# A change to a kernel

A Trainium2 kernel in Tile. Each change is traced through the code before it is run; then its result is given, and at the end why.

## The inputs

From the reference program:

~~~python
D_MODEL = 1024
BATCH = 1
SEQ = 512
DEPTH = 1
CHUNK = 64
Q_BLOCK = 128
HEAD_DIM = 64
H_DIFF = 4
H_FOX = 6
H_CHUNK = 6
N_PREV_CHUNKS = 8
REL_CLIP = 128
D_FF = 2816
CONV_WIDTH = 3
PLE_DIM = 256
EPS = 1e-6
NEG_INF = -1e30
W_DIFF = H_DIFF * HEAD_DIM
W_FOX = H_FOX * HEAD_DIM
W_CHUNK = H_CHUNK * HEAD_DIM
MIX_WIDTH = W_DIFF + W_FOX + W_CHUNK
IN_SIZES = (W_DIFF,) * 5 + (W_FOX,) * 3 + (H_FOX,) + (W_CHUNK,) * 3
IN_COLS = sum(IN_SIZES)
IN_SPLITS = tuple(int(c) for c in np.cumsum(IN_SIZES)[:-1])
ALIBI_SLOPES = tuple(2.0 ** (-8.0 * (h + 1) / H_DIFF) for h in range(H_DIFF))
kernel_name = "hymba_style_chunk_causal_hybrid_block"
_drawn_inputs = setup_inputs
def setup_inputs(seed: int = 0) -> dict:
    key = jax.random.key(seed)
    ks = jax.random.split(key, 20)
    f32 = jnp.float32
    nrm = lambda k, shape, s: jax.random.normal(k, shape, f32) * s
    gain = lambda k, shape: 1.0 + 0.05 * jax.random.normal(k, shape, f32)
    return {
        "x": jax.random.normal(ks[0], (BATCH, SEQ, D_MODEL), f32),
        "p": jax.random.normal(ks[1], (DEPTH, BATCH, SEQ, PLE_DIM), f32),
        "ln_mix": gain(ks[2], (DEPTH, D_MODEL)),
        "w_in": nrm(ks[3], (DEPTH, D_MODEL, IN_COLS), D_MODEL ** -0.5),
        "qk_gain": gain(ks[4], (DEPTH, 6, HEAD_DIM)),
        "lam_params": nrm(ks[5], (DEPTH, 4, HEAD_DIM), 0.1),
        "subln_gain": gain(ks[6], (DEPTH, HEAD_DIM)),
        "fgate_bias": jax.random.uniform(ks[7], (DEPTH, H_FOX), f32, 1.0, 4.0),
        "rel_bias": nrm(ks[8], (DEPTH, H_CHUNK, 2 * REL_CLIP + 1), 0.1),
        "w_out": nrm(ks[9], (DEPTH, MIX_WIDTH, D_MODEL), MIX_WIDTH ** -0.5),
        "ln_ffn": gain(ks[10], (DEPTH, D_MODEL)),
        "w_up": nrm(ks[11], (DEPTH, D_MODEL, 2 * D_FF), D_MODEL ** -0.5),
        "conv_w": nrm(ks[12], (DEPTH, CONV_WIDTH, 2 * D_FF), CONV_WIDTH ** -0.5),
        "conv_b": nrm(ks[13], (DEPTH, 2 * D_FF), 0.02),
        "w_down": nrm(ks[14], (DEPTH, D_FF, D_MODEL), D_FF ** -0.5),
        "ln_ple": gain(ks[15], (DEPTH, D_MODEL)),
        "w_ple_gate": nrm(ks[16], (DEPTH, D_MODEL, D_MODEL), D_MODEL ** -0.5),
        "w_ple_proj": nrm(ks[17], (DEPTH, PLE_DIM, D_MODEL), PLE_DIM ** -0.5),
    }
def setup_inputs(seed=0):
    import zlib
    import numpy as np
    out = dict(_drawn_inputs(seed))
    spreads = {}
    factors = {'subln_gain': 2.674, 'rel_bias': 8.0, 'conv_b': 4.475, 'ln_ple': 21.549}
    for name, (base, spread) in spreads.items():
        noise = np.random.default_rng([zlib.crc32(name.encode()), seed]).standard_normal(out[name].shape)
        drawn = base * np.exp(spread * noise) if base else spread * noise
        out[name] = __import__('jax').numpy.asarray(drawn.astype(out[name].dtype))
    for name, factor in factors.items():
        out[name] = (out[name] * factor).astype(out[name].dtype)
    return out
~~~

## The kernel

This version passes the check below.

~~~python
from contextlib import ExitStack
import concourse.bass as bass
import concourse.tile as tile
from concourse import mybir
from concourse.masks import make_identity
from concourse._compat import with_exitstack
F32 = mybir.dt.float32
F32R = mybir.dt.float32r
BF16 = mybir.dt.bfloat16
AF = mybir.ActivationFunctionType
ALU = mybir.AluOpType
AX = mybir.AxisListType
P = 128
D = 1024
S = 512
NT = S // P
KD = D // P
HD = 64
FF = 2816
NF = FF // P
PLE = 256
EPS = 1e-6
NEG = -1e30
CLIP = 128
NREL = 2 * CLIP + 1
LAM0 = 0.2
SLOPES = [2.0 ** (-8.0 * (h + 1) / 4) for h in range(4)]
IN_COLS = 3590
@with_exitstack
def kernel_body(ctx: ExitStack, tc: tile.TileContext, x, p, ln_mix, w_in, qk_gain,
                             lam_params, subln_gain, fgate_bias, rel_bias, w_out, ln_ffn, w_up,
                             conv_w, conv_b, w_down, ln_ple, w_ple_gate, w_ple_proj, out):
    nc = tc.nc
    x = x[0]
    p = p[0, 0]
    out = out[0]
    w_in, w_out, w_up, w_down = w_in[0], w_out[0], w_up[0], w_down[0]
    w_ple_gate, w_ple_proj = w_ple_gate[0], w_ple_proj[0]
    def f32(ap):
        return ap.bitcast(F32)
    cp = ctx.enter_context(tc.tile_pool(name="cp", bufs=1))
    dp = ctx.enter_context(tc.tile_pool(name="dp", bufs=1, space=bass.MemoryType.DRAM))
    ps = ctx.enter_context(tc.tile_pool(name="ps", bufs=1, space=bass.MemoryType.PSUM))
    def bank(tag, name):
        return ps.tile([P, 512], F32, tag=tag, bufs={"z": 2, "s": 2, "t": 3, "o": 1}[tag], name=name)
    Th = [cp.tile([P, 4, S], F32R, tag=f"Th{g}", name=f"Th{g}") for g in range(2)]
    Tl = [cp.tile([P, 4, S], F32R, tag=f"Tl{g}", name=f"Tl{g}") for g in range(2)]
    ident = cp.tile([P, P], F32, tag="ident", name="ident")
    make_identity(nc, ident)
    nhalf = cp.tile([P, 8], F32, tag="nhalf", name="nhalf")
    nc.vector.memset(nhalf, -0.5)
    onec = cp.tile([P, 1], F32, tag="onec", name="onec")
    nc.vector.memset(onec, 1.0)
    rstd = cp.tile([P, NT, 4], F32, tag="rstd", name="rstd")
    nc.scalar.preload_act_table_set("natural_log_exp_and_others")
    cols0 = cp.tile([P, 96], F32, tag="cols0", name="cols0")
    cols1 = cp.tile([P, 96], F32, tag="cols1", name="cols1")
    def load_gain(pool, tag, bufs, vec, name):
        g = pool.tile([P, D], F32, tag=tag, bufs=bufs, name=name)
        nc.sync.dma_start(out=g, in_=bass.AP(vec.tensor, vec.offset, [[0, P], [1, D]]))
        return g
    pi_cm = tc.tile_pool(name="pi", bufs=1)
    pi = pi_cm.__enter__()
    W = {"pool": pi, "n": 768, "raw": 3, "hi": 7, "lo": 7}
    def load_w(src_fn, n, name):
        wp, we = W["pool"], W["n"]
        raw = wp.tile([P, we], F32, tag="wraw", bufs=W["raw"], name=f"{name}_r")
        for dst, src in src_fn(raw):
            nc.sync.dma_start(out=dst, in_=src)
        hi = wp.tile([P, we], F32R, tag="whi", bufs=W["hi"], name=f"{name}_h")
        lo = wp.tile([P, we], F32R, tag="wlo", bufs=W["lo"], name=f"{name}_l")
        nc.scalar.copy(hi[:, :n], raw[:, :n])
        nc.vector.tensor_tensor(out=lo[:, :n], in0=raw[:, :n], in1=f32(hi[:, :n]), op=ALU.subtract)
        return hi, lo
    def load_rect(w, k0, nk, c0, ncol, name):
        rows = w[k0 * P : (k0 + nk) * P, c0 : c0 + ncol].rearrange("(k p) c -> p k c", p=P)
        def fn(raw):
            return [(raw[:, : nk * ncol].rearrange("p (k c) -> p k c", k=nk), rows)]
        hi, lo = load_w(fn, nk * ncol, name)
        v = lambda t: t[:, : nk * ncol].rearrange("p (k c) -> p k c", k=nk)
        return v(hi), v(lo)
    def mm3(acc, ah, al, bh, bl, first, last):
        nc.tensor.matmul(acc, ah, bh, start=first, stop=False)
        nc.tensor.matmul(acc, ah, bl, start=False, stop=False)
        nc.tensor.matmul(acc, al, bh, start=False, stop=last)
    def token_stats(t, src, junk):
        r = rstd[:, t, :]
        nc.scalar.activation(junk, src, AF.Square, accum_out=r[:, 0:1])
        nc.gpsimd.tensor_scalar(r[:, 1:2], r[:, 0:1], 1.0 / D, EPS, ALU.mult, ALU.add)
        nc.gpsimd.tensor_tensor(out=r[:, 2:3], in0=r[:, 1:2], in1=nhalf[:, 0:1], op=ALU.pow)
        nc.gpsimd.tensor_scalar(r[:, 3:4], r[:, 2:3], r[:, 2:3], 1.0 / HD, ALU.mult, ALU.mult)
    def norm_tile(t, src, gain, name, scaled, tmp):
        if scaled:
            token_stats(t, src, tmp(BF16, 2, f"{name}_sq{t}"))
        for g in range(2):
            hn = tmp(F32, 1, f"{name}_hn{t}_{g}")
            c = slice(g * S, (g + 1) * S)
            if scaled:
                nc.vector.scalar_tensor_tensor(hn, src[:, c], rstd[:, t, 2:3], gain[:, c], ALU.mult, ALU.mult)
            else:
                nc.vector.tensor_tensor(out=hn, in0=src[:, c], in1=gain[:, c], op=ALU.mult)
            pt = bank("t", f"{name}_t{t}_{g}")
            for k in range(4):
                nc.tensor.transpose(pt[:, k * P : (k + 1) * P], hn[:, k * P : (k + 1) * P], ident)
            v = pt.rearrange("p (k c) -> p k c", k=4)
            dh = Th[g][:, :, t * P : (t + 1) * P]
            dl = Tl[g][:, :, t * P : (t + 1) * P]
            nc.scalar.copy(dh, v)
            nc.vector.tensor_tensor(out=dl, in0=v, in1=f32(dh), op=ALU.subtract)
        if not scaled:
            token_stats(t, src, tmp(BF16, 2, f"{name}_sq{t}"))
    def tcol(T, k, t):
        return T[k // 4][:, k % 4, t * P : (t + 1) * P]
    p1 = tc.tile_pool(name="p1", bufs=1, side="right")
    ap = p1.__enter__()
    def in_w(c0, stride, ngrp, extra, name):
        n = ngrp * P + extra
        res = []
        for kk in range(KD // 2):
            def fn(raw):
                v = raw[:, : 2 * n].rearrange("p (k c) -> p k c", k=2)
                o = []
                for k in range(2):
                    src = bass.AP(w_in.tensor, w_in.offset + (2 * kk + k) * P * IN_COLS + c0,
                                  [[IN_COLS, P], [stride, ngrp], [1, P]])
                    o.append((v[:, k, 0 : ngrp * P].rearrange("p (g c) -> p g c", g=ngrp), src))
                if extra:
                    src = bass.AP(w_in.tensor, w_in.offset + 2 * kk * P * IN_COLS + 2432,
                                  [[IN_COLS, P], [P * IN_COLS, 2], [1, 6]])
                    o.append((v[:, :, ngrp * P : n], src))
                return o
            hi, lo = load_w(fn, 2 * n, f"{name}_{kk}")
            v = lambda t: t[:, : 2 * n].rearrange("p (k c) -> p k c", k=2)
            res.append((v(hi), v(lo)))
        return res, n
    def load_x(t):
        xt = ap.tile([P, D], F32, tag="o", bufs=4, name=f"x{t}")
        nc.sync.dma_start(out=xt, in_=x[t * P : (t + 1) * P, :])
        return xt
    xs = [load_x(0)]
    g_mix = load_gain(ap, "zn", 2, ln_mix[0], "g_mix")
    first_w = in_w(0, 512, 3, 0, "A0")
    for t in range(1, NT):
        xs.append(load_x(t))
    for t in range(NT):
        norm_tile(t, xs[t], g_mix, "n1", False,
                  lambda dt, m, n: ap.tile([P, S * m], dt, tag="opair", bufs=5, name=n))
    rows0 = ap.tile([P, P], F32, tag="e0", bufs=2, name="rows0")
    rows1 = ap.tile([P, P], F32, tag="e0", bufs=2, name="rows1")
    nc.gpsimd.memset(rows0, 0.0)
    nc.gpsimd.memset(rows1, 0.0)
    for j in range(2):
        nc.sync.dma_start(out=rows0[0:6, j * HD : (j + 1) * HD], in_=qk_gain[0])
        nc.sync.dma_start(out=rows0[6:7, j * HD : (j + 1) * HD], in_=subln_gain)
    nc.sync.dma_start(out=rows0[8:52, :], in_=conv_w[0, 0].rearrange("(f p) -> f p", p=P))
    nc.sync.dma_start(out=rows0[52:96, :], in_=conv_w[0, 1].rearrange("(f p) -> f p", p=P))
    nc.sync.dma_start(out=rows1[8:52, :], in_=conv_w[0, 2].rearrange("(f p) -> f p", p=P))
    nc.sync.dma_start(out=rows1[52:96, :], in_=conv_b[0].rearrange("(f p) -> f p", p=P))
    fgb = ap.tile([P, 6], F32, tag="fgb", name="fgb")
    nc.sync.dma_start(out=fgb, in_=bass.AP(fgate_bias.tensor, fgate_bias.offset, [[0, P], [1, 6]]))
    lam_t = ap.tile([P, 4, HD], F32, tag="e1", bufs=2, name="lam_t")
    nc.sync.dma_start(out=lam_t, in_=bass.AP(lam_params.tensor, lam_params.offset, [[0, P], [HD, 4], [1, HD]]))
    relt = ap.tile([6, NREL], F32, tag="e1", bufs=2, name="relt")
    nc.sync.dma_start(out=relt, in_=rel_bias[0])
    pc = bank("t", "pc")
    nc.tensor.transpose(pc[:, 0:P], rows0, ident)
    nc.tensor.transpose(pc[:, P : 2 * P], rows1, ident)
    nc.vector.tensor_copy(cols0, pc[:, 0:96])
    nc.vector.tensor_copy(cols1, pc[:, P : P + 96])
    gq = cp.tile([P, 8], F32, tag="gq", name="gq")
    nc.gpsimd.tensor_scalar(gq[:, 0:6], cols0[:, 0:6], HD ** -0.5, 1.0, ALU.mult, ALU.mult)
    nc.gpsimd.tensor_scalar(gq[:, 6:7], cols0[:, 6:7], 1.0 - LAM0, 1.0, ALU.mult, ALU.mult)
    lam_p = ap.tile([P, 2, HD], F32, tag="e0", bufs=2, name="lam_p")
    nc.vector.tensor_tensor(out=lam_p[:, 0, :], in0=lam_t[:, 0, :], in1=lam_t[:, 1, :], op=ALU.mult)
    nc.vector.tensor_tensor(out=lam_p[:, 1, :], in0=lam_t[:, 2, :], in1=lam_t[:, 3, :], op=ALU.mult)
    lam_s = ap.tile([P, 4], F32, tag="lams", name="lam_s")
    nc.vector.tensor_reduce(out=lam_s[:, 0:2], in_=lam_p, axis=AX.X, op=ALU.add)
    nc.scalar.activation(lam_s[:, 2:4], lam_s[:, 0:2], AF.Exp)
    nlam = ap.tile([P, 1], F32, tag="nlam", name="nlam")
    nc.vector.tensor_tensor(out=nlam, in0=lam_s[:, 3:4], in1=lam_s[:, 2:3], op=ALU.subtract)
    nc.gpsimd.tensor_scalar(nlam, nlam, -LAM0, 1.0, ALU.add, ALU.mult)
    EU = 640
    ec = ap.tile([6, EU - NREL], F32, tag="e2", bufs=2, name="ec")
    nc.vector.memset(ec, 0.0)
    nc.vector.tensor_scalar(ec, ec, relt[:, NREL - 1 : NREL], 1.0, ALU.add, ALU.mult)
    er = ap.tile([6, NREL], F32, tag="e2", bufs=2, name="er")
    rev = bass.AP(relt.tensor, relt.offset + NREL - 1, [relt.ap[0], [-1, NREL]])
    nc.vector.tensor_copy(er, rev)
    rel_d = dp.tile([6, EU], F32, tag="rel_d", name="rel_d")
    nc.sync.dma_start(out=rel_d[:, : EU - NREL], in_=ec)
    nc.sync.dma_start(out=rel_d[:, EU - NREL :], in_=er)
    rel_x = dp.tile([6, P, EU], F32, tag="rel_x", name="rel_x")
    nc.sync.dma_start(out=rel_x, in_=bass.AP(rel_d.tensor, rel_d.offset, [[EU, 6], [0, P], [1, EU]]))
    dist = ap.tile([P, S], F32, tag="fbias", bufs=3, name="dist")
    nc.gpsimd.iota(dist, [[-1, S]], base=384, channel_multiplier=1, allow_small_or_imprecise_dtypes=True)
    nc.vector.scalar_tensor_tensor(dist, dist, -1.0, dist, ALU.mult, ALU.max)
    bones = ap.tile([P, P], F32, tag="bones", name="bones")
    nc.gpsimd.memset(bones, 0.0)
    nc.gpsimd.memset(bones[0:HD, 0:HD], 1.0)
    nc.gpsimd.memset(bones[HD:P, HD:P], 1.0)
    fg = ap.tile([P, NT, P], F32, tag="fbias", bufs=3, name="fg")
    nc.vector.memset(fg, 0.0)
    def qk_zn(z, zn, t, name):
        sq = ap.tile([P, 2 * P], F32, tag="sq", bufs=1, name=f"{name}_sq{t}")
        nc.scalar.activation(sq, z[:, 0 : 2 * P], AF.Square)
        rs = ap.tile([P, 8], F32, tag="rs", bufs=3, name=f"{name}_rs{t}")
        nc.vector.tensor_reduce(out=rs[:, 0:4], in_=sq.rearrange("p (g c) -> p g c", c=HD), axis=AX.X, op=ALU.add)
        nc.gpsimd.tensor_scalar(rs[:, 0:4], rs[:, 0:4], rstd[:, t, 3:4], EPS, ALU.mult, ALU.add)
        nc.gpsimd.tensor_tensor(out=rs[:, 4:8], in0=rs[:, 0:4], in1=nhalf[:, 0:4], op=ALU.pow)
        nc.gpsimd.tensor_scalar(rs[:, 4:8], rs[:, 4:8], rstd[:, t, 2:3], 1.0, ALU.mult, ALU.mult)
        nc.vector.tensor_tensor(out=zn[:, t, :].rearrange("p (g c) -> p g c", c=HD),
                                in0=z[:, 0 : 2 * P].rearrange("p (g c) -> p g c", c=HD),
                                in1=rs[:, 4:8].unsqueeze(2).broadcast_to([P, 4, HD]), op=ALU.mult)
    def split_cols(zn, j, g, name):
        pt = bank("t", f"{name}_p")
        for t in range(NT):
            nc.tensor.transpose(pt[:, t * P : (t + 1) * P], zn[:, t, j * P : (j + 1) * P], ident)
        th = ap.tile([P, S], F32R, tag="qkh", bufs=6, name=f"{name}_h")
        tl = ap.tile([P, S], F32R, tag="qkl", bufs=6, name=f"{name}_l")
        nc.scalar.activation(th, pt, AF.Identity, scale=g)
        nc.vector.scalar_tensor_tensor(tl, pt, g, f32(th), ALU.mult, ALU.subtract)
        return th, tl
    def project(ws, n, t, acc):
        for k in range(KD):
            wh, wl = ws[k // 2]
            mm3(acc[:, :n], tcol(Th, k, t), tcol(Tl, k, t), wh[:, k % 2, :], wl[:, k % 2, :], k == 0, k == KD - 1)
    def in_pair(kind, i):
        name = f"{kind}{i}"
        if kind == "A":
            ws, n = first_w if i == 0 else in_w(i * P, 512, 3, 0, name)
        elif kind == "B":
            ws, n = in_w(1280 + i * P, 384, 3, 0, name)
        else:
            ws, n = in_w(2438 + i * P, 384, 3, 0, name)
        gi = {"A": 0, "B": 2, "C": 4}[kind]
        V = ap.tile([P, NT, 2 * P], F32R, tag="V", bufs=3, name=f"{name}_V")
        zn = ap.tile([P, NT, 2 * P], F32, tag="zn", bufs=2, name=f"{name}_zn")
        for t in range(NT):
            z = bank("z", f"{name}_z{t}")
            project(ws, n, t, z)
            vh = bass.AP(V.tensor, V[:, t, :].offset, [V.ap[0], [192, 2], [1, HD]])
            zv = z[:, 2 * P : 3 * P].rearrange("p (g c) -> p g c", c=HD)
            nc.scalar.activation(vh, zv, AF.Copy, scale=rstd[:, t, 2:3])
            nc.vector.scalar_tensor_tensor(V[:, t, HD : HD + P].rearrange("p (g c) -> p g c", c=HD), zv,
                                           rstd[:, t, 2:3], f32(vh), ALU.mult, ALU.subtract)
            qk_zn(z, zn, t, name)
        maps = [split_cols(zn, 0, gq[:, gi : gi + 1], f"{name}_q")
                + split_cols(zn, 1, cols0[:, gi + 1 : gi + 2], f"{name}_k")]
        if kind == "A":
            extra = 6 if i == 0 else 0
            ws, n = in_w(256 + i * P, 512, 2, extra, name + "b")
            zn = ap.tile([P, NT, 2 * P], F32, tag="zn", bufs=2, name=f"{name}_znb")
            for t in range(NT):
                z = bank("z", f"{name}_zb{t}")
                project(ws, n, t, z)
                if extra:
                    nc.vector.scalar_tensor_tensor(fg[:, t, 0:6], z[:, 2 * P : 2 * P + 6], rstd[:, t, 2:3], fgb,
                                                   ALU.mult, ALU.add)
                qk_zn(z, zn, t, name + "b")
            maps.append(split_cols(zn, 0, gq[:, 0:1], f"{name}_q2")
                        + split_cols(zn, 1, cols0[:, 1:2], f"{name}_k2"))
        return maps, V
    fk_d = dp.tile([6, S], F32, tag="fk_d", name="fk_d")
    fq = ap.tile([P, NT, 8], F32, tag="fq", name="fq")
    def forget_cumsum():
        xv = fg[:, :, 0:6]
        fa = ap.tile([P, NT, 6], F32, tag="fa", name="fa")
        nc.vector.scalar_tensor_tensor(fa, xv, -1.0, xv, ALU.mult, ALU.max)
        nc.scalar.activation(fa, fa, AF.Exp, scale=-1.0)
        nc.scalar.activation(fa, fa, AF.Ln, bias=onec)
        nc.vector.scalar_tensor_tensor(xv, xv, 0.0, fa, ALU.min, ALU.subtract)
        pf = bank("t", "pf")
        for t in range(NT):
            nc.tensor.transpose(pf[:, t * P : (t + 1) * P], fg[:, t, :], ident)
        fs = ap.tile([P, S], F32, tag="bias", bufs=3, name="fs")
        ones = ap.tile([P, S], F32, tag="bias", bufs=3, name="f_ones")
        nc.gpsimd.memset(ones, 1.0)
        nc.vector.tensor_tensor_scan(fs, ones, pf, 0.0, ALU.mult, ALU.add)
        nc.sync.dma_start(out=fk_d, in_=fs[0:6, :])
        pq = bank("t", "pq")
        for t in range(NT):
            nc.tensor.transpose(pq[:, t * P : (t + 1) * P], fs[:, t * P : (t + 1) * P], ident)
        nc.vector.tensor_copy(fq[:, :, 0:6], pq.rearrange("p (t c) -> p t c", t=NT)[:, :, 0:6])
    ptc = [[ap.tile([P, S], F32R, tag=f"ptc{a}{b}", name=f"ptc{a}{b}") for b in range(2)] for a in range(1)]
    for a in range(1):
        for b in range(2):
            nc.scalar.activation(ptc[a][b][:, 0:P], ident, AF.Copy, scale=0.0)
    head_no = [0]
    def head_bias(kind, hd):
        tb = ap.tile([P, S], F32, tag="bias", bufs=3, name=f"bias_{kind}{hd}")
        if kind == "A":
            nc.gpsimd.tensor_scalar(tb, dist, -SLOPES[hd], 1.0, ALU.mult, ALU.mult)
        elif kind == "C":
            src = bass.AP(rel_x.tensor, rel_x[hd].offset + P - 1, [[EU - 1, P], [1, S]])
            nc.sync.dma_start(out=tb, in_=src)
        else:
            nc.sync.dma_start(out=tb, in_=bass.AP(fk_d.tensor, fk_d[hd : hd + 1, :].offset, [[0, P], [1, S]]))
        if kind != "B":
            nc.gpsimd.memset(tb[0:HD, S - HD : S], NEG)
            return lambda qb: tb[:, S - (qb + 1) * P : S]
        def get(qb):
            L = (qb + 1) * P
            fb = ap.tile([P, S], F32, tag="fbias", bufs=3, name=f"fb_{hd}_{qb}")
            nc.gpsimd.tensor_scalar(fb[:, :L], tb[:, :L], -1.0, fq[:, qb, hd : hd + 1], ALU.mult, ALU.add)
            nc.gpsimd.affine_select(fb[:, qb * P : L], fb[:, qb * P : L], pattern=[[-1, P]],
                                    compare_op=ALU.is_ge, fill=NEG, base=0, channel_multiplier=1)
            return fb[:, :L]
        return get
    def softmax_map(m, base, qb, bias, name):
        L = (qb + 1) * P
        N = max(L, 256)
        qh, ql, kh, kl = (t[base : base + HD, :] for t in m)
        q0 = qb * P
        sp = bank("s", f"{name}_s")
        nc.tensor.matmul(sp[:, :N], qh[:, q0 : q0 + P], kh[:, :N], start=True, stop=False)
        nc.tensor.matmul(sp[:, :N], qh[:, q0 : q0 + P], kl[:, :N], start=False, stop=False)
        nc.tensor.matmul(sp[:, :N], ql[:, q0 : q0 + P], kh[:, :N], start=False, stop=True)
        e = ap.tile([P, L], F32, tag=f"e{qb}", bufs=2, name=f"{name}_e")
        st = ap.tile([P, 4], F32, tag="st", bufs=8, name=f"{name}_st")
        nc.vector.tensor_tensor_reduce(out=e, in0=sp[:, :L], in1=bias, scale=-1.0, scalar=3.0e38,
                                       op0=ALU.add, op1=ALU.min, accum_out=st[:, 0:1])
        nc.scalar.activation(e, e, AF.Exp, scale=-1.0, bias=st[:, 0:1], accum_out=st[:, 1:2])
        nc.vector.reciprocal(st[:, 2:3], st[:, 1:2])
        return e, st
    def attention(kind, i, maps, V):
        name = f"{kind}{i}"
        opair = ap.tile([P, S], F32, tag="opair", bufs=5, name=f"{name}_o")
        for hh in range(2):
            base = hh * HD
            hd = 2 * i + hh
            bias = head_bias(kind, hd)
            probs = []
            for qb in range(NT):
                L = (qb + 1) * P
                bq = bias(qb)
                e, st = softmax_map(maps[0], base, qb, bq, f"{name}_{hh}_{qb}")
                if kind == "A":
                    e2, st2 = softmax_map(maps[1], base, qb, bq, f"{name}_{hh}_{qb}b")
                    nc.gpsimd.tensor_scalar(e2, e2, st2[:, 2:3], nlam, ALU.mult, ALU.mult)
                    nc.vector.scalar_tensor_tensor(e, e, st[:, 2:3], e2, ALU.mult, ALU.add)
                else:
                    nc.gpsimd.tensor_scalar(e, e, st[:, 2:3], 1.0, ALU.mult, ALU.mult)
                probs.append(e)
            tiles = []
            cz = ptc[head_no[0] % len(ptc)]
            head_no[0] += 1
            for kb in range(2):
                n = (NT - kb) * P
                pt = bank("t", f"{name}_{hh}_pt{kb}")
                for qb in range(kb, NT):
                    nc.tensor.transpose(pt[:, (qb - kb) * P : (qb - kb + 1) * P], probs[qb][:, kb * P : (kb + 1) * P], ident)
                th = ap.tile([P, S], F32R, tag="pth", bufs=3, name=f"{name}_{hh}_pth{kb}")
                tl = ap.tile([P, S], F32R, tag="ptl", bufs=3, name=f"{name}_{hh}_ptl{kb}")
                nc.scalar.copy(th[:, :n], pt[:, :n])
                nc.vector.tensor_tensor(out=tl[:, :n], in0=pt[:, :n], in1=f32(th[:, :n]), op=ALU.subtract)
                tiles.append((th[:, :n], tl[:, :n]))
            pt = bank("t", f"{name}_{hh}_ptc")
            nc.tensor.transpose(pt[:, P : 2 * P], probs[3][:, 3 * P : 4 * P], ident)
            nc.tensor.transpose(pt[:, 2 * P : 3 * P], probs[2][:, 2 * P : 3 * P], ident)
            nc.tensor.transpose(pt[:, 3 * P : 4 * P], probs[3][:, 2 * P : 3 * P], ident)
            th, tl = cz
            nc.scalar.copy(th[:, P:], pt[:, P:])
            nc.vector.tensor_tensor(out=tl[:, P:], in0=pt[:, P:], in1=f32(th[:, P:]), op=ALU.subtract)
            tiles.append((th[:, 2 * P :], tl[:, 2 * P :]))
            tiles.append((th[:, : 2 * P], tl[:, : 2 * P]))
            po = bank("o", f"{name}_{hh}_po")
            for kb in range(NT):
                off = min(kb, 2) * P
                v = V[:, kb, hh * P : (hh + 1) * P]
                for j in range(2):
                    nc.tensor.matmul(po[:, off:], v, tiles[kb][j], start=kb == 0 and j == 0, stop=kb == 3 and j == 1)
            other = HD - base
            tmp = ap.tile([P, S], F32, tag="otmp", bufs=1, name=f"{name}_{hh}_ot")
            nc.scalar.copy(tmp[base : base + HD, :], po[other : other + HD, :])
            nc.vector.tensor_tensor(out=opair[base : base + HD, :], in0=po[base : base + HD, :],
                                    in1=tmp[base : base + HD, :], op=ALU.add)
        if kind == "A":
            sq = ap.tile([P, S], F32, tag="otmp", bufs=1, name=f"{name}_osq")
            nc.scalar.activation(sq, opair, AF.Square)
            pm = bank("o", f"{name}_pm")
            nc.tensor.matmul(pm, bones, sq, start=True, stop=True)
            mt = ap.tile([P, S], F32, tag="fbias", bufs=3, name=f"{name}_mt")
            nc.vector.tensor_scalar(mt, pm, 1.0 / HD, EPS, ALU.mult, ALU.add)
            y = ap.tile([P, S], F32, tag="fbias", bufs=3, name=f"{name}_y")
            nc.scalar.activation(y, mt, AF.Ln)
            nc.scalar.activation(y, y, AF.Exp, scale=-0.5)
            nc.vector.tensor_tensor(out=sq, in0=y, in1=y, op=ALU.mult)
            nc.vector.scalar_tensor_tensor(sq, sq, -0.5, mt, ALU.mult, ALU.mult)
            nc.vector.scalar_tensor_tensor(y, sq, 1.5, y, ALU.add, ALU.mult)
            nc.vector.scalar_tensor_tensor(opair, opair, gq[:, 6:7], y, ALU.mult, ALU.mult)
        return opair
    def split_o(k, opair):
        if k < 4:
            oh, ol = Th[0][:, k, :], Tl[0][:, k, :]
        else:
            o = ap.tile([P, 2, S], F32R, tag="o", bufs=4, name=f"o{k}")
            oh, ol = o[:, 0], o[:, 1]
        nc.scalar.copy(oh, opair)
        nc.vector.tensor_tensor(out=ol, in0=opair, in1=f32(oh), op=ALU.subtract)
        return oh, ol
    def out_proj(ks, oT, h):
        wts = {}
        for n in range(2):
            for k in range(ks[0], ks[-1], 2):
                hi, lo = load_rect(w_out, k, 2, n * S, S, f"wo{k}_{n}")
                wts[k], wts[k + 1] = (hi[:, 0], lo[:, 0]), (hi[:, 1], lo[:, 1])
            for t in range(NT):
                acc = bank("z", f"wo_{ks[0]}_{n}_{t}")
                for k in ks:
                    a, b = (o[:, t * P : (t + 1) * P] for o in oT[k])
                    mm3(acc, a, b, wts[k][0], wts[k][1], k == ks[0], k == ks[-1])
                hv = h[:, t, n * S : (n + 1) * S]
                nc.vector.tensor_tensor(out=hv, in0=hv, in1=acc, op=ALU.add)
    pairs = [("A", 0), ("A", 1), ("B", 0), ("B", 1), ("B", 2), ("C", 0), ("C", 1), ("C", 2)]
    oT = []
    cur = in_pair(*pairs[0])
    forget_cumsum()
    for n, pr in enumerate(pairs):
        o = attention(*pr, *cur)
        oT.append(o if n < 4 else split_o(n, o))
        if n + 1 < len(pairs):
            cur = in_pair(*pairs[n + 1])
        if n + 2 == len(pairs):
            pi_cm.__exit__(None, None, None)
            W.update(pool=ctx.enter_context(tc.tile_pool(name="w3", bufs=1, reuse_waits="tile")), n=1024, raw=3, hi=4, lo=4)
            h = W["pool"].tile([P, NT, D], F32, tag="h", name="h")
            for t in range(NT):
                nc.sync.dma_start(out=h[:, t, :], in_=x[t * P : (t + 1) * P, :])
    for k in range(4):
        oT[k] = split_o(k, oT[k])
    out_proj([0, 1, 2, 3], oT, h)
    out_proj([4, 5, 6, 7], oT, h)
    p1.__exit__(None, None, None)
    mp = ctx.enter_context(tc.tile_pool(name="mp", bufs=1, side="right", reuse_waits="tile"))
    def mtmp(dt, m, name):
        return mp.tile([P, S * m], dt, tag="conv", bufs=6, name=name)
    g_ffn = load_gain(mp, "gain", 1, ln_ffn[0], "g_ffn")
    for t in range(NT):
        norm_tile(t, h[:, t, :], g_ffn, "n2", True, mtmp)
    pproj = mp.tile([P, NT, D], F32, tag="pproj", name="pproj")
    def ple_proj():
        pT = []
        pin = mp.tile([P, NT, PLE], F32, tag="pin", name="pin")
        nc.sync.dma_start(out=pin, in_=p.rearrange("(t p) c -> p t c", p=P))
        for k in range(2):
            pt = bank("t", f"pT{k}")
            for t in range(NT):
                nc.tensor.transpose(pt[:, t * P : (t + 1) * P], pin[:, t, k * P : (k + 1) * P], ident)
            th = mp.tile([P, S], F32R, tag=f"pTh{k}", name=f"pTh{k}")
            tl = mp.tile([P, S], F32R, tag=f"pTl{k}", name=f"pTl{k}")
            nc.scalar.copy(th, pt)
            nc.vector.tensor_tensor(out=tl, in0=pt, in1=f32(th), op=ALU.subtract)
            pT.append((th, tl))
        for n in range(2):
            hi, lo = load_rect(w_ple_proj, 0, 2, n * S, S, f"wpp{n}")
            for t in range(NT):
                acc = bank("z", f"pp_{n}_{t}")
                for k in range(2):
                    a, b = (o[:, t * P : (t + 1) * P] for o in pT[k])
                    mm3(acc, a, b, hi[:, k], lo[:, k], k == 0, k == 1)
                nc.scalar.copy(pproj[:, t, n * S : (n + 1) * S], acc)
    def up_tile(f, halves):
        hi, lo = load_rect(w_up, 0, KD, f * P, P, f"wu{f}")
        u = bank("z" if f < NF else "s", f"u{f}")
        step = S // halves
        for a in range(halves):
            c = slice(a * step, (a + 1) * step)
            for k in range(KD):
                mm3(u[:, c], hi[:, k], lo[:, k], Th[k // 4][:, k % 4, c], Tl[k // 4][:, k % 4, c], k == 0, k == KD - 1)
        c = mp.tile([P, S], F32, tag="conv", bufs=6, name=f"c{f}")
        nc.scalar.activation(c, u, AF.Identity, scale=cols1[:, 8 + f : 9 + f], bias=cols1[:, 52 + f : 53 + f])
        nc.vector.scalar_tensor_tensor(c[:, 1:], u[:, : S - 1], cols0[:, 52 + f : 53 + f], c[:, 1:], ALU.mult, ALU.add)
        nc.vector.scalar_tensor_tensor(c[:, 2:], u[:, : S - 2], cols0[:, 8 + f : 9 + f], c[:, 2:], ALU.mult, ALU.add)
        return c
    def ff_tile(f, halves=1):
        cg = up_tile(f, halves)
        cv = up_tile(NF + f, halves)
        nc.scalar.activation(cg, cg, AF.Silu)
        nc.vector.tensor_tensor(out=cg, in0=cg, in1=cv, op=ALU.mult)
        gh = mp.tile([P, S], F32R, tag="gh", bufs=12, name=f"gh{f}")
        gl = mp.tile([P, S], F32R, tag="gl", bufs=12, name=f"gl{f}")
        nc.scalar.copy(gh, cg)
        nc.vector.tensor_tensor(out=gl, in0=cg, in1=f32(gh), op=ALU.subtract)
        return gh, gl
    def down(fs, gT):
        for n in range(2):
            accs = [bank("t" if t < 3 else "o", f"dn_{fs[0]}_{n}_{t}") for t in range(NT)]
            for f in fs:
                if (f - fs[0]) % 2 == 0:
                    hi, lo = load_rect(w_down, f, 2, n * S, S, f"wd{f}_{n}")
                j = (f - fs[0]) % 2
                for t in range(NT):
                    a, b = (g[:, t * P : (t + 1) * P] for g in gT[f])
                    mm3(accs[t], a, b, hi[:, j], lo[:, j], f == fs[0], f == fs[-1])
            for t in range(NT):
                hv = h[:, t, n * S : (n + 1) * S]
                nc.vector.tensor_tensor(out=hv, in0=hv, in1=accs[t], op=ALU.add)
    gT = {}
    for f in range(12):
        gT[f] = ff_tile(f, 2 if f < 1 else 1)
        if f == 2:
            ple_proj()
    down(list(range(12)), gT)
    for f in range(12, NF):
        gT[f] = ff_tile(f)
    down(list(range(12, NF)), gT)
    g_ple = load_gain(mp, "gain", 1, ln_ple[0], "g_ple")
    for t in range(NT):
        norm_tile(t, h[:, t, :], g_ple, "n3", False, mtmp)
    for n in range(2):
        ws = []
        for k in range(0, KD, 2):
            hi, lo = load_rect(w_ple_gate, k, 2, n * S, S, f"wg{k}_{n}")
            ws += [(hi[:, 0], lo[:, 0]), (hi[:, 1], lo[:, 1])]
        for t in range(NT):
            acc = bank("z", f"pg_{n}_{t}")
            for k in range(KD):
                mm3(acc, tcol(Th, k, t), tcol(Tl, k, t), ws[k][0], ws[k][1], k == 0, k == KD - 1)
            y = mp.tile([P, S], F32, tag="conv", bufs=6, name=f"y{n}_{t}")
            c = slice(n * S, (n + 1) * S)
            nc.scalar.activation(y, acc, AF.Sigmoid, scale=rstd[:, t, 2:3])
            nc.vector.tensor_tensor(out=y, in0=y, in1=pproj[:, t, c], op=ALU.mult)
            nc.vector.tensor_tensor(out=y, in0=y, in1=h[:, t, c], op=ALU.add)
            nc.sync.dma_start(out=out[t * P : (t + 1) * P, c], in_=y)
_INS = ['x', 'p', 'ln_mix', 'w_in', 'qk_gain', 'lam_params', 'subln_gain', 'fgate_bias', 'rel_bias',
        'w_out', 'ln_ffn', 'w_up', 'conv_w', 'conv_b', 'w_down', 'ln_ple', 'w_ple_gate', 'w_ple_proj']
_OUTS = [((1, 512, 1024), 'float32')]
def kernel(**inputs):
    import numpy as _np
    import concourse.bacc as _bacc
    import concourse.tile as _tile
    from concourse import mybir as _mybir
    from concourse.bass_utils import run_bass_kernel_spmd as _run
    nc = _bacc.Bacc("TRN2", target_bir_lowering=False, num_devices=1)
    arrays, args = {}, []
    for name in _INS:
        a = _np.ascontiguousarray(inputs[name])
        arrays[f"in_{name}_dram"] = a
        args.append(nc.dram_tensor(f"in_{name}_dram", a.shape, _mybir.dt.from_np(a.dtype), kind="ExternalInput").ap())
    for i, (shape, dtype) in enumerate(_OUTS):
        dt = _mybir.dt.from_np(_np.dtype(dtype))
        args.append(nc.dram_tensor(f"out_{i}_dram", shape, dt, kind="ExternalOutput").ap())
    with _tile.TileContext(nc, schedule_with_timeline_sim=True) as tc:
        kernel_body(tc, *args)
    r = _run(nc, [arrays], core_ids=[0])
    got = tuple(r.results[0][f"out_{i}_dram"] for i in range(len(_OUTS)))
    return got[0]
~~~

## The check

Each version is built for the chip and then run in the instruction-level simulator with its race detector on. The run must end, and the outputs must be finite and agree with the reference within bounds. A version can fail by a data race, a semaphore race, a deadlock, NaN or inf, wrong values, a read of memory that it has not written, or a refusal by the build. The simulator fills memory that was never written with NaN and refuses most reads of bytes that still belong to an earlier tile. Tile gives a tile its slot at its first write; tiles of one tag take their slots in the order in which the code first writes them, while other ready work may be reordered; a deadlock over slots is found when the kernel is built.

## Change 1, to the kernel above

~~~diff
--- before.py
+++ after.py
@@ -61,24 +61,23 @@
         return g
     pi_cm = tc.tile_pool(name="pi", bufs=1)
     pi = pi_cm.__enter__()
-    W = {"pool": pi, "n": 768, "raw": 3, "hi": 7, "lo": 7}
-    def load_w(src_fn, n, name):
+    W = {"pool": pi, "n": 768, "raw": 4, "hi": 8, "lo": 8}
+    def load_w(src_fn, nk, m, n, name):
         wp, we = W["pool"], W["n"]
         raw = wp.tile([P, we], F32, tag="wraw", bufs=W["raw"], name=f"{name}_r")
         for dst, src in src_fn(raw):
             nc.sync.dma_start(out=dst, in_=src)
         hi = wp.tile([P, we], F32R, tag="whi", bufs=W["hi"], name=f"{name}_h")
         lo = wp.tile([P, we], F32R, tag="wlo", bufs=W["lo"], name=f"{name}_l")
-        nc.scalar.copy(hi[:, :n], raw[:, :n])
-        nc.vector.tensor_tensor(out=lo[:, :n], in0=raw[:, :n], in1=f32(hi[:, :n]), op=ALU.subtract)
-        return hi, lo
+        hv, lv = (t[:, : nk * n].rearrange("p (k c) -> p k c", k=nk) for t in (hi, lo))
+        rv = raw[:, : nk * m].rearrange("p (k c) -> p k c", k=nk)
+        nc.scalar.copy(hv[:, :, :m], rv)
+        nc.vector.tensor_tensor(out=lv[:, :, :m], in0=rv, in1=f32(hv[:, :, :m]), op=ALU.subtract)
+        return hv, lv
     def load_rect(w, k0, nk, c0, ncol, name):
         rows = w[k0 * P : (k0 + nk) * P, c0 : c0 + ncol].rearrange("(k p) c -> p k c", p=P)
-        def fn(raw):
-            return [(raw[:, : nk * ncol].rearrange("p (k c) -> p k c", k=nk), rows)]
-        hi, lo = load_w(fn, nk * ncol, name)
-        v = lambda t: t[:, : nk * ncol].rearrange("p (k c) -> p k c", k=nk)
-        return v(hi), v(lo)
+        return load_w(lambda raw: [(raw[:, : nk * ncol].rearrange("p (k c) -> p k c", k=nk), rows)],
+                      nk, ncol, ncol, name)
     def mm3(acc, ah, al, bh, bl, first, last):
         nc.tensor.matmul(acc, ah, bh, start=first, stop=False)
         nc.tensor.matmul(acc, ah, bl, start=False, stop=False)
@@ -115,23 +114,19 @@
     ap = p1.__enter__()
     def in_w(c0, stride, ngrp, extra, name):
         n = ngrp * P + extra
+        m = ngrp * P
         res = []
         for kk in range(KD // 2):
             def fn(raw):
-                v = raw[:, : 2 * n].rearrange("p (k c) -> p k c", k=2)
-                o = []
-                for k in range(2):
-                    src = bass.AP(w_in.tensor, w_in.offset + (2 * kk + k) * P * IN_COLS + c0,
-                                  [[IN_COLS, P], [stride, ngrp], [1, P]])
-                    o.append((v[:, k, 0 : ngrp * P].rearrange("p (g c) -> p g c", g=ngrp), src))
-                if extra:
-                    src = bass.AP(w_in.tensor, w_in.offset + 2 * kk * P * IN_COLS + 2432,
-                                  [[IN_COLS, P], [P * IN_COLS, 2], [1, 6]])
-                    o.append((v[:, :, ngrp * P : n], src))
-                return o
-            hi, lo = load_w(fn, 2 * n, f"{name}_{kk}")
-            v = lambda t: t[:, : 2 * n].rearrange("p (k c) -> p k c", k=2)
-            res.append((v(hi), v(lo)))
+                v = raw[:, : 2 * m].rearrange("p (k g c) -> p k g c", k=2, g=ngrp)
+                return [(v[:, k], bass.AP(w_in.tensor, w_in.offset + (2 * kk + k) * P * IN_COLS + c0,
+                                          [[IN_COLS, P], [stride, ngrp], [1, P]])) for k in range(2)]
+            hi, lo = load_w(fn, 2, m, n, f"{name}_{kk}")
+            if extra:
+                src = wfg[:, 2 * kk : 2 * kk + 2, :]
+                nc.scalar.copy(hi[:, :, m:n], src)
+                nc.vector.tensor_tensor(out=lo[:, :, m:n], in0=src, in1=f32(hi[:, :, m:n]), op=ALU.subtract)
+            res.append((hi, lo))
         return res, n
     def load_x(t):
         xt = ap.tile([P, D], F32, tag="o", bufs=4, name=f"x{t}")
@@ -160,7 +155,7 @@
     nc.sync.dma_start(out=fgb, in_=bass.AP(fgate_bias.tensor, fgate_bias.offset, [[0, P], [1, 6]]))
     lam_t = ap.tile([P, 4, HD], F32, tag="e1", bufs=2, name="lam_t")
     nc.sync.dma_start(out=lam_t, in_=bass.AP(lam_params.tensor, lam_params.offset, [[0, P], [HD, 4], [1, HD]]))
-    relt = ap.tile([6, NREL], F32, tag="e1", bufs=2, name="relt")
+    relt = ap.tile([6, NREL], F32, tag="relt", name="relt")
     nc.sync.dma_start(out=relt, in_=rel_bias[0])
     pc = bank("t", "pc")
     nc.tensor.transpose(pc[:, 0:P], rows0, ident)
@@ -180,17 +175,18 @@
     nc.vector.tensor_tensor(out=nlam, in0=lam_s[:, 3:4], in1=lam_s[:, 2:3], op=ALU.subtract)
     nc.gpsimd.tensor_scalar(nlam, nlam, -LAM0, 1.0, ALU.add, ALU.mult)
     EU = 640
-    ec = ap.tile([6, EU - NREL], F32, tag="e2", bufs=2, name="ec")
-    nc.vector.memset(ec, 0.0)
-    nc.vector.tensor_scalar(ec, ec, relt[:, NREL - 1 : NREL], 1.0, ALU.add, ALU.mult)
-    er = ap.tile([6, NREL], F32, tag="e2", bufs=2, name="er")
-    rev = bass.AP(relt.tensor, relt.offset + NREL - 1, [relt.ap[0], [-1, NREL]])
-    nc.vector.tensor_copy(er, rev)
-    rel_d = dp.tile([6, EU], F32, tag="rel_d", name="rel_d")
-    nc.sync.dma_start(out=rel_d[:, : EU - NREL], in_=ec)
-    nc.sync.dma_start(out=rel_d[:, EU - NREL :], in_=er)
-    rel_x = dp.tile([6, P, EU], F32, tag="rel_x", name="rel_x")
-    nc.sync.dma_start(out=rel_x, in_=bass.AP(rel_d.tensor, rel_d.offset, [[EU, 6], [0, P], [1, EU]]))
+    rel_x = dp.tile([6, P, 640], F32, tag="rel_x", name="rel_x")
+    def rel_tables():
+        ec = ap.tile([6, EU - NREL], F32, tag="e2", bufs=2, name="ec")
+        nc.vector.memset(ec, 0.0)
+        nc.vector.tensor_scalar(ec, ec, relt[:, NREL - 1 : NREL], 1.0, ALU.add, ALU.mult)
+        er = ap.tile([6, NREL], F32, tag="e2", bufs=2, name="er")
+        rev = bass.AP(relt.tensor, relt.offset + NREL - 1, [relt.ap[0], [-1, NREL]])
+        nc.vector.tensor_copy(er, rev)
+        rel_d = dp.tile([6, EU], F32, tag="rel_d", name="rel_d")
+        nc.sync.dma_start(out=rel_d[:, : EU - NREL], in_=ec)
+        nc.sync.dma_start(out=rel_d[:, EU - NREL :], in_=er)
+        nc.sync.dma_start(out=rel_x, in_=bass.AP(rel_d.tensor, rel_d.offset, [[EU, 6], [0, P], [1, EU]]))
     dist = ap.tile([P, S], F32, tag="fbias", bufs=3, name="dist")
     nc.gpsimd.iota(dist, [[-1, S]], base=384, channel_multiplier=1, allow_small_or_imprecise_dtypes=True)
     nc.vector.scalar_tensor_tensor(dist, dist, -1.0, dist, ALU.mult, ALU.max)
@@ -198,6 +194,8 @@
     nc.gpsimd.memset(bones, 0.0)
     nc.gpsimd.memset(bones[0:HD, 0:HD], 1.0)
     nc.gpsimd.memset(bones[HD:P, HD:P], 1.0)
+    wfg = ap.tile([P, KD, 6], F32, tag="wfg", name="wfg")
+    nc.sync.dma_start(out=wfg, in_=w_in[:, 2432:2438].rearrange("(k p) c -> p k c", p=P))
     fg = ap.tile([P, NT, P], F32, tag="fbias", bufs=3, name="fg")
     nc.vector.memset(fg, 0.0)
     def qk_zn(z, zn, t, name):
@@ -420,6 +418,8 @@
         oT.append(o if n < 4 else split_o(n, o))
         if n + 1 < len(pairs):
             cur = in_pair(*pairs[n + 1])
+        if n == 1:
+            rel_tables()
         if n + 2 == len(pairs):
             pi_cm.__exit__(None, None, None)
             W.update(pool=ctx.enter_context(tc.tile_pool(name="w3", bufs=1, reuse_waits="tile")), n=1024, raw=3, hi=4, lo=4)
~~~

### Trace

1. The hunks in order.
- `W`: tags `wraw` 3 to 4 slots, `whi` and `wlo` 7 to 8 each, 768 fp32 per slot, pool `pi`.
- `load_w`: new parameters `nk, m, n`; the copy and subtraction run on 3-D views, and views are returned.
- `load_rect`: passes `nk, ncol, ncol`.
- `in_w`: raw holds only `2*m` columns; the six extra columns come from `wfg`.
- `relt`: own tag, one slot, instead of `e1`.
- The `ec`, `er`, `rel_d` and `rel_x` writes move into `rel_tables()`; `rel_x` is still created early.
- `wfg` `[P, 8, 6]` is new, with one DMA.
- The main loop calls `rel_tables()` at `n == 1`.

2. Does SBUF still hold everything? Per partition, slots rounded to 32 bytes.
- `cp`: Th and Tl 32768, ident 512, nhalf 32, onec 32, rstd 64, cols0 and cols1 768, gq 32, in all 34208.
- `pi`: (4+8+8) × 3072 = 61440; it was 17 × 3072 = 52224.
- `p1`, large tags: o 16384, zn 8192, opair 10240, V 12288, qkh 12288, qkl 12288, bias 6144, fbias 6144, pth 6144, ptl 6144, ptc 4096, otmp 2048. Sum 102400.
- `p1`, the rest: e0 1024, e1 2048, e2 3072, e3 4096, fgb, lams and nlam 96, relt 1056, bones 512, wfg 192, sq 1024, rs 96, fq 128, fa 96, st 256. Sum 13696.

`p1` is therefore 116096, and the total is 34208 + 61440 + 116096 = 211744. The Trainium skill's SBUF page gives 224 KiB active less 16 KiB of descriptor scratch, which is about 208 KiB. That leaves about 1,200 bytes, so the sum fits, narrowly.

3. What about the `w3` phase, when `p1` is still open? `w3` is 11 × 4096 + 16384 (`h`) = 61440, the same size as the new `pi`, so the total is again 211744. Before the change this phase stood at 210560: `e1` had two slots of 1056 and there was no `relt` or `wfg`. The peak therefore rises by 1184 bytes only. An unseen reservation would have to lie between about 1,200 and 2,400 bytes to refuse this version and admit the old one; no printed line shows one. The `mp` phase has no changed tag.

4. Does every caller match `load_w(src_fn, nk, m, n, name)`? There are two: `load_rect` gives `nk, ncol, ncol`, and `in_w` gives `2, m, n`. For `load_rect(w_up, 0, KD, f * P, P, ...)` the view is 8 × 128 = 1024, equal to `W["n"]` by then. For `w_out` it is 2 × 512 = 1024. For `in_w` with `ngrp=3`, 2 × 384 = 768 fills the slot exactly. With `ngrp=2, extra=6`, hi uses 2 × 262 = 524 and raw 512. All are in bounds.

5. Are all columns that the matmul reads written? In A0b `project(ws, 262, t, z)` reads `wh[:, k % 2, :]`, 262 columns at offset 0 or 262 of the slot. `nc.scalar.copy(hv[:, :, :m], rv)` writes 0..255 of each k. `nc.scalar.copy(hi[:, :, m:n], src)` writes 256..261 of each k, and the vector subtraction does the same for lo. No gap remains. In other calls `extra` is 0, so m = n and the first copy covers everything. Both writers of hi put out F32R through ScalarE, and lo comes from VectorE, as for the rest of the slot. Shapes for kk=0: src `[P, 2, 6]`, out `[P, 2, 6]`. All operands lie in SBUF, fp32 at 4-byte multiples, at partition 0.

6. Does raw receive the right data? `v` is `[P, 2, g, 128]`, and `v[:, k]` is filled from row block `2*kk + k` with stride `stride` over groups. For kk=3, k=1 that is block 7, the last. `rv` reads `raw[:, : nk * m]`, just the bytes written. The lambda and `fn` are called inside `load_w`, so `kk` is current.

7. Is `wfg` the same data as the removed DMA? The removed source started at `2 * kk * P * IN_COLS + 2432`, with steps `IN_COLS` over partitions and `P * IN_COLS` over k. `w_in[:, 2432:2438].rearrange("(k p) c -> p k c", p=P)` puts row k·128+p into `wfg[p, k]`; the slice `2*kk : 2*kk+2` picks the same blocks. Is the name bound before use? `first_w = in_w(0, 512, 3, 0, "A0")` runs earlier but has `extra` 0 and skips the branch. The only call with 6 sits inside `in_pair("A", 0)`, after `wfg` is assigned and loaded. It has its own tag, so nothing overwrites it, and the tile dependency orders the DMA before both engine reads.

8. Does `relt` survive until `rel_tables()`? It is written once by DMA and now read after two attentions and `in_pair("B", 0)`. Tag `relt` has one tile for one slot, and `p1` closes much later. Had it stayed in `e1`, the `probs` tiles would have needed that slot; the new tag removes this. `lam_t` alone now precedes the attention tiles in `e1`, and its readers are the `lam_p` products.

9. Can tag `e2` deadlock? Its order is now A0 and A1 tiles (two maps, `qb=2`, two heads), then `ec`, `er`, then B0 tiles. `ec` takes a slot released by the transposes of an A1 head, all earlier in the code. `ec` needs `relt` and VectorE; `er` likewise, in the second slot. Each is released by its DMA into `rel_d`, which waits for nothing in B0. B0's `e` for `qb=2` then gets `ec`'s slot. Every edge points backwards in the code, so no cycle forms, the sync queue included: B0's weight loads precede these DMAs.

10. Is `rel_x` written before its first read? `head_bias` reads it only for kind C. C0 is pair 5, while `rel_tables()` runs in iteration 1. The chain is `ec` and `er`, two DMAs into disjoint ranges 0..382 and 383..639 of `rel_d`, then one DMA reading all of `rel_d` into `rel_x`. The DMA page of the Trainium skill says a DMA that reads what another wrote needs the first one's completion semaphore. `rel_d` and `rel_x` are tiles and the framework tracks RAW on them, so it puts that wait in. The C read touches offset 127 + p·639 + c, at most 127 + 81153 + 511 = 81791, inside 128 × 640 = 81920. The literal 640 equals `EU`.

11. Do the extra slots alter any wait? With eight `whi` slots, A0's four and A0b's four are live together, and B's four reuse the oldest after their matmuls. Within the tags `wraw`, `whi` and `wlo` of `pi`, more slots only remove waits. At `pi_cm.__exit__` C2's weights may still be in use; `w3` starts at the same base with `reuse_waits="tile"`, so new writes wait for the old tiles.

12. Weighing: no fault was followed to a failure. Values should match, because the same numbers travel by another path. The riskiest new access is the late read of `relt` in `rel_tables()`, closed by `tag="relt"`. The remaining risk is the build running out of space with about 1,200 bytes to spare. The forecast is a pass.

Verdict before the run: it passes the check (chance of passing: 86 in 100).

### Result

The version passed the check.

## Why change 1 passed

A near version deadlocked:

~~~text
DeadlockException: Deadlock detected!
Tile bias_A3_1361 (needed by I-1362, InstTensorScalarPtr from kernel.py::290) is waiting for a slot of tag 'bias' of pool 'p1' (bufs=3); all of that tag's slots are held by bias_A0_634, bias_A1_752, bias_A2_1243.
Tile A0_0_1b_e_670 (needed by I-672, InstCustomDveAnt from kernel.py::318) is waiting for a slot of tag 'e1' of pool 'p1' (bufs=2); all of that tag's slots are held by A0_0_1_e_661, relt_228.
Tile A0_0_2b_s_686 (needed by I-687, InstMatmult from kernel.py::313) is waiting for a slot of tag 's' of pool 'ps' (bufs=2); all of that tag's slots are held by A0_0_1b_s_666, A0_0_2_s_677.
[cut]
~~~

From that version to this one:

~~~diff
--- before.py
+++ after.py
@@ -119,7 +119,7 @@
         for kk in range(KD // 2):
             def fn(raw):
-                src = bass.AP(w_in.tensor, w_in.offset + 2 * kk * P * IN_COLS + c0,
-                              [[IN_COLS, P], [P * IN_COLS, 2], [stride, ngrp], [1, P]])
-                return [(raw[:, : 2 * m].rearrange("p (k g c) -> p k g c", k=2, g=ngrp), src)]
+                v = raw[:, : 2 * m].rearrange("p (k g c) -> p k g c", k=2, g=ngrp)
+                return [(v[:, k], bass.AP(w_in.tensor, w_in.offset + (2 * kk + k) * P * IN_COLS + c0,
+                                          [[IN_COLS, P], [stride, ngrp], [1, P]])) for k in range(2)]
             hi, lo = load_w(fn, 2, m, n, f"{name}_{kk}")
             if extra:
@@ -156,5 +156,5 @@
     lam_t = ap.tile([P, 4, HD], F32, tag="e1", bufs=2, name="lam_t")
     nc.sync.dma_start(out=lam_t, in_=bass.AP(lam_params.tensor, lam_params.offset, [[0, P], [HD, 4], [1, HD]]))
-    relt = ap.tile([6, NREL], F32, tag="e1", bufs=2, name="relt")
+    relt = ap.tile([6, NREL], F32, tag="relt", name="relt")
     nc.sync.dma_start(out=relt, in_=rel_bias[0])
     pc = bank("t", "pc")
~~~

`rel_tables()` now runs at `n == 1`, after the attentions of A0 and A1, so `relt` must stay alive through both. Kind A needs both slots of tag `e1` at `qb` 1: `e` from `maps[0]` is held until it is combined with `e2` from `maps[1]` and transposed.

The line that keeps this right is `relt = ap.tile([6, NREL], F32, tag="relt", name="relt")`. `e1` then carries only `lam_t` before the attention tiles, and `lam_t` is finished at the `lam_p` products.

The near version left `relt` in `e1`. Its message names the pair: `A0_0_1b_e_670` waits while `A0_0_1_e_661` and `relt_228` hold the slots. The first holder needs the waiting tile before it can be released. The second is released only after `ec` and `er` read it, and those need `e2` slots behind the A0 and A1 tiles of that tag. The waits on `s` and `bias` likely follow from this one.

The rule is from the check's text and the message: tiles of one tag get slots in code order. In the kernel before the change `relt` also stood in `e1`, but `ec` and `er` were written before any attention, which freed it. The near version gave no program; nothing of it reached a chip.

The trace in hindsight. Step 8 decided it: it placed the late read of `relt` after two attentions and said that in `e1` "the `probs` tiles would have needed that slot", which the near version's message bears out. Step 9 rightly cleared `e2`, but its "`ec` takes a slot released by the transposes of an A1 head" is not exact. The first `e2` slot to come free holds the second map's tile, whose last reader is the `nc.vector.scalar_tensor_tensor` that combines it into `e`; only the first map's tile waits for the transposes. Both readers are earlier in the code, so no cycle forms.

Step 11 is false in "B's four reuse the oldest" as what follows A0b: A1's four come next and reuse A0's slots, then A1b's four, and only then B0's. Its conclusion is unaffected.

The space sums recount as given: 211744 against about 208 KiB, with about 1,200 left. The pass settles the doubt about an unseen reservation.

To carry over. When a tile's last reader is moved past code that rotates through the same tag, count how many slots of that tag one step of that code must hold at once, and check that the moved tile has a slot of its own.
